# A change to a kernel

A Trainium2 kernel in raw Bass. Each change is traced through the code before it is run; then its result is given, and at the end why.

## The inputs

From the reference program:

~~~python
D_MODEL = 1024
BATCH = 1
SEQ = 256
DEPTH = 2
N_MIXERS = 2
Q_BLOCK = 128
ROPE_THETA = 10000.0
NORM_EPS = 1e-6
DIFF_HEAD_DIM = 64
DIFF_HEADS = D_MODEL // (2 * DIFF_HEAD_DIM)
DIFF_QK_WIDTH = DIFF_HEADS * 2 * DIFF_HEAD_DIM
DIFF_V_DIM = 2 * DIFF_HEAD_DIM
DIFF_V_WIDTH = DIFF_HEADS * DIFF_V_DIM
MLA_NOPE = 128
MLA_ROPE = 64
MLA_QK_DIM = MLA_NOPE + MLA_ROPE
MLA_V = 128
MLA_HEADS = D_MODEL // MLA_V
MLA_Q_LORA = 3 * D_MODEL // 8
MLA_KV_LORA = D_MODEL // 4
MLA_A_WIDTH = MLA_Q_LORA + MLA_KV_LORA + MLA_ROPE
N_GROUPS = 8
EXPERTS_PER_GROUP = 8
N_EXPERTS = N_GROUPS * EXPERTS_PER_GROUP
TOP_K = 2
EXPERT_FF = D_MODEL // 4
DEPTH_2 = 1
HEAD_DIM = 64
N_HEADS_SWA = D_MODEL // (2 * HEAD_DIM)
N_KV_SWA = max(1, N_HEADS_SWA // 4)
N_HEADS_FOX = D_MODEL // (2 * HEAD_DIM)
WINDOW = 128
BLOCK = 128
D_FF = ((8 * D_MODEL // 3 + 127) // 128) * 128
CONV_WIDTH = 3
EPS = 1e-6
NEG = -1e30
Q_A = N_HEADS_SWA * HEAD_DIM
KV_A = N_KV_SWA * HEAD_DIM
F_B = N_HEADS_FOX
def setup_inputs(seed=0):
    out = dict(first_inputs(seed))
    for name, value in second_inputs(seed + 1).items():
        if name != "x":
            out[name + "_2"] = value
    return out
def setup_inputs(seed=0):
    import zlib
    import numpy as np
    out = dict(_drawn_inputs(seed))
    spreads = {}
    factors = {'diff_lambda_k2': 4.106,
     'mla_q_a_norm': 5.603,
     'mla_kv_a_norm': 2.992,
     'mla_q_norm': 7.694,
     'mla_k_norm': 5.313,
     'moe_b_group': 3.882,
     'moe_b_expert': 3.93,
     'b_ada_2': 3.371,
     'g_attn_2': 7.717,
     'b_f_2': 3.42,
     'sinks_2': 170.309,
     'g_mlp_2': 4.803,
     'conv_b_2': 8.0}
    for name, (base, spread) in spreads.items():
        noise = np.random.default_rng([zlib.crc32(name.encode()), seed]).standard_normal(out[name].shape)
        drawn = base * np.exp(spread * noise) if base else spread * noise
        out[name] = __import__('jax').numpy.asarray(drawn.astype(out[name].dtype))
    for name, factor in factors.items():
        out[name] = (out[name] * factor).astype(out[name].dtype)
    return out
~~~

## The kernel

This version passes the check below. Parts that the changes do not touch are left out, as marked.

~~~python
import math
from contextlib import ExitStack
import numpy as np
import concourse.bass as bass
from concourse import mybir
ALU = mybir.AluOpType
ACT = mybir.ActivationFunctionType
F32 = mybir.dt.float32
I32 = mybir.dt.int32
AX = mybir.AxisListType.X
P = 128
S = 256
TT = S // P
D = 1024
DC = D // P
# ... lines 16 to 18 left out
NB = 512
RING = 12
# ... lines 21 to 27 left out
EXTRA = 4
# ... lines 29 to 33 left out
ROT = 64
MLA_Q, MLA_KV, MLA_QK, NOPE = 384, 256, 192, 128
# ... lines 36 to 39 left out
SPAN = 3 * P
# ... lines 41 to 69 left out
    diagonal, earlier = np.where(k <= q, q - k, FAR), np.where(q + P - k < WINDOW, q + P - k, FAR)
    dist = np.concatenate([diagonal, earlier, diagonal], 1)
    before = (np.arange(P)[:, None] < np.arange(P)[None, :]).astype(np.float32)
# ... lines 73 to 75 left out
KEPT = dict(ident=P, before=P, ones=P, rope=2 * TT * ROT, causal=SPAN)
LATER = dict(upto=P, dist=SPAN, experts=2 * P + 4 * E + 8)
def build(nc, t, out):
    with ExitStack() as ctx:
# ... lines 80 to 86 left out
        def sem(name):
            return Signal(ctx.enter_context(nc.semaphore(name)))
        counted_up = {}
        def shared(kind, total):
# ... lines 91 to 93 left out
            counted_up[kind][1] += total
# ... lines 95 to 97 left out
        hT = sb("hT", [P, DC, S])
# ... lines 99 to 102 left out
        pT = sb("pT", [P, 2 * SPAN])
# ... lines 104 to 109 left out
        ident, ones, before = at["ident"], at["ones"], at["before"]
        later = {}
        for name, width in LATER.items():
            later[name] = t["constants"][:, offset:offset + width]
# ... lines 114 to 134 left out
        eb = pT[:, 0:2 * FF].rearrange("p (b n) -> p b n", b=2)
        modrow = sb("modrow", [P, NB])
# ... lines 137 to 139 left out
        bank = [ctx.enter_context(nc.psum_tensor(f"bank{i}", [P, NB], F32)) for i in range(8)]
        mod_dram = nc.dram_tensor("mod_scratch", (6 * D,), F32, kind="Internal").ap()
        loaded = sem("loaded")
        unit_full = [sem(f"unit_full{i}") for i in range(RING + EXTRA)]
        unit_done = sem("unit_done")
        dve_step, pool_step = sem("dve_step"), sem("pool_step")
# ... lines 146 to 153 left out
        units = []
        cursor, filled, held = [0], [0] * (RING + EXTRA), [None] * (RING + EXTRA)
        def take(s, view=None, src=None):
            filled[s] += 1
            units.append((view, src, s, filled[s], held[s]))
            held[s] = len(units) - 1
            return held[s]
        def plan(view, src):
            cursor[0] += 1
            return take((cursor[0] - 1) % RING, view, src)
        def plan_experts():
            base = len(units)
# ... lines 166 to 169 left out
        def slot(u):
            s = units[u][2]
            return ring[:, s, :] if s < RING else BC[:, (s - RING) * UNIT:(s - RING + 1) * UNIT]
        def load_unit(sp, u):
            view, src, s, nth, earlier = units[u]
            if earlier is not None:
                sp.wait_ge(*unit_done(earlier + 1))
            sp.dma_start(view(slot(u)), src).then_inc(unit_full[s].sem, 16)
        def unit_here(pe, u):
            pe.wait_ge(*unit_full[units[u][2]](16 * units[u][3]))
        class Stage:
            tensor = vector = scalar = gpsimd = sync = staticmethod(lambda eng: None)
        def norm_stage(tile_ready, gain, shift=None, extra=(), late_root=False):
# ... lines 183 to 202 left out
            def turn(pe, tt):
                if late_root:
                    tile_ready(pe, tt)
                else:
                    pe.wait_ge(*scaled(tt + 1))
                rows = X if late_root else hn
                for c in range(DC):
                    i = nc.tensor.transpose(bank[4 + 2 * tt + c // 4][:, (c % 4) * P:(c % 4 + 1) * P],
                                            rows[:, tt, c:D:DC], ident)
                i.then_inc(turned.sem, 1)
            def evac(eng, tt, scalar):
# ... lines 214 to 216 left out
                for k in range(4):
                    c = k + 4 * scalar
                    dst, ps = hT[:, c, tt * P:(tt + 1) * P], bank[4 + 2 * tt + scalar][:, k * P:(k + 1) * P]
# ... lines 220 to 226 left out
                i.then_inc((out_a if scalar else out_v).sem, 1)
            def tile(pe, tt):
                pe.wait_ge(*out_v(tt + 1))
                pe.wait_ge(*out_a(tt + 1))
            def have_root(eng):
                eng.wait_ge(*rooted(TT))
# ... lines 233 to 244 stand in the diff
            products.product(pe, 1)
        def close_vector(dve, products, norm, first_added=True):
            if not first_added:
                products.add(dve, 0, 0)
            products.add(dve, 0, 1)
            norm.scale(dve, 0)
            products.add(dve, 1, 0)
            norm.evac(dve, 0, 0)
            products.add(dve, 1, 1)
            norm.scale(dve, 1)
            norm.evac(dve, 1, 0)
        def close_scalar(act, norm):
            for tt in range(TT):
                norm.square(act, tt)
                norm.evac(act, tt, 1)
        def close_vector_late(dve, products, norm, first_added=True):
# ... lines 261 to 264 left out
            norm.evac(dve, 0, 0)
            products.add(dve, 1, 1)
            norm.evac(dve, 1, 0)
        def close_tensor_short(pe, products, norm):
# ... lines 269 to 271 left out
            norm.turn(pe, 0)
        class OutStage:
            def __init__(self, blocks, add_to, heads_norm=None, gain=None):
                self.blocks, self.add_to, self.heads_norm, self.gain = blocks, add_to, heads_norm, gain
# ... lines 276 to 280 left out
            def turn_heads(self, pe, tt, g, heads_ready):
                heads_ready(pe, tt, g)
                for k in range(4):
                    c = 4 * g + k
                    i = nc.tensor.transpose(self.turn_bank(tt, g)[:, k * P:(k + 1) * P], hn[:, tt, c * P:(c + 1) * P], ident)
                i.then_inc(self.turned.sem, 1)
            def evac_heads(self, eng, tt, g):
                eng.wait_ge(*self.turned(2 * tt + g + 1))
                dst = hT[:, 4 * g:4 * g + 4, tt * P:(tt + 1) * P]
# ... lines 290 to 301 left out
            def pieces(self, pe, first, last):
                for k in range(first, last):
# ... lines 304 to 307 left out
                    u, view = self.blocks[n][1][g][0:2]
                    unit_here(pe, u)
                    i = nc.tensor.matmul(bank[2 + n][:, :], hT[:, c, 0:P], view(slot(u))[:, c % 4, :], start=(c == 0),
# ... lines 311 to 313 left out
            def product(self, pe, n):
                for u, view, cn, _ in self.blocks[n][1]:
                    unit_here(pe, u)
                    g = self.blocks[n][1].index((u, view, cn, False))
                    for c in range(4 * g, 4 * g + 4):
                        self.heads_in(pe, 1, c)
                        i = nc.tensor.matmul(bank[n][:, :], hT[:, c, P:S], view(slot(u))[:, c % 4, :], start=(c == 0),
                                             stop=(c == DC - 1))
                    i.then_inc(unit_done.sem, 1)
            def add(self, dve, tt, n):
                if tt == 0:
                    dve.wait_ge(*self.summed(n + 1))
                else:
                    dve.wait_ge(*unit_done(self.blocks[n][1][-1][0] + 1))
                self.add_to(tt, n, bank[2 * (1 - tt) + n][:, :]).then_inc(self.added.sem, 1)
            def ready(self, eng, tt):
                eng.wait_ge(*self.added(2 * (tt + 1)))
# ... lines 331 to 360 left out
                        self.heads_norm(dve, 0, 1)
                if i == (HEADS + 2 if self.heads_norm else HEADS):
                    self.evac_heads(dve, 0, 1)
                if i == 2 * HEADS - 1:
                    self.add(dve, 0, 0)
            def vector_end(self, dve):
# ... lines 367 to 373 stand in the diff
                return bank[sbanks[2 * (n % 2) + tt]]
            def last_unit(n):
                return blocks[n][1][-1][0]
            def tensor(pe):
                for n, (w, parts) in enumerate(blocks):
                    if n >= 2:
                        pe.wait_ge(*copied(2 * (n - 1)))
                    total = sum(p[2] for p in parts)
                    for tiles in ([(0,), (1,)] if n == 0 else [(0, 1)]):
                        if n == 0:
# ... lines 384 to 392 stand in the diff
                            if tiles[-1] == 1:
                                i.then_inc((unit_done if not keep else kept[0]).sem, 1)
            kept = [sem(name + "_kept")] if any(p[3] for b in blocks for p in b[1]) else [None]
            kept_of = {}
            count = 0
            for n, (w, parts) in enumerate(blocks):
                if parts[-1][3]:
                    count += 1
                    kept_of[n] = count
            def block_ready(eng, n):
                if n in kept_of:
                    eng.wait_ge(*kept[0](kept_of[n]))
                else:
                    eng.wait_ge(*unit_done(last_unit(n) + 1))
            def drain(eng):
                for n, (w, parts) in enumerate(blocks):
                    block_ready(eng, n)
                    for tt in range(TT):
                        evac(eng, n, tt, ps(n, tt)[:, 0:w]).then_inc(copied.sem, 1)
                    if fold:
                        fold(eng, n)
            st.tensor, st.drain, st.copied = tensor, drain, copied
            return st
        def square_units(w, ncols, order="(p c)", kc=DC, per=4, col0=0, nb=NB):
            src = w.rearrange("(p c) n -> p c n", c=kc) if order == "(p c)" else w.rearrange("(c p) n -> p c n", p=P)
            blocks = []
            for n0 in range(0, ncols, nb):
                wd = min(nb, ncols - n0)
                parts = []
                for c0 in range(0, kc, per):
                    cn = min(per, kc - c0)
                    def view(a, wd=wd, cn=cn):
                        return a[:, 0:cn * wd].rearrange("p (c n) -> p c n", c=cn)
                    u = plan(view, src[:, c0:c0 + cn, col0 + n0:col0 + n0 + wd])
                    parts.append((u, view, cn, False))
                blocks.append((wd, parts))
            return blocks
        def turn_stage(name, ready, jobs, scalar_only=False, fill_ready=None, bank0=4):
# ... lines 431 to 437 left out
            def tensor(pe):
                ready(pe)
                for f, fill in enumerate(fills):
# ... lines 441 to 444 left out
                    for k, (src, w, dst, scale) in enumerate(fill):
                        for tt in range(TT):
                            i = nc.tensor.transpose(bank[bank0 + f % 2][0:w, k * S + tt * P:k * S + (tt + 1) * P],
                                                    src(tt), ident)
                    i.then_inc(turned.sem, 1)
            def evac(eng, scalar):
                for f, fill in enumerate(fills):
# ... lines 452 to 454 left out
                    for k, (src, w, dst, scale) in enumerate(fill):
                        ps = bank[bank0 + f % 2][0:w, k * S:(k + 1) * S]
# ... lines 457 to 465 left out
            def vector(dve):
                evac(dve, False)
            def scalar(act):
                evac(act, True)
# ... lines 470 to 472 left out
            st.tensor, st.vector, st.scalar, st.ready = tensor, vector, scalar, done
            return st
        SC = BC[:, 8192:8192 + 6 * S].rearrange("p (b m s) -> p b m s", b=3, m=2)
        def attention_stage(name, ready, heads, scale, bias, out, filler=None, mix=False, sink=0, squares=None,
                            turned_in=pT, heads_ready=None, beside=None):
# ... lines 478 to 495 left out
            def tensor(pe):
                ready(pe)
# ... lines 498 to 509 left out
                def turn(i):
                    tt, h, w = place(i)
                    pe.wait_ge(*(mixed if mix else exped)(i + 1))
                    if i >= 1:
                        pe.wait_ge(*copied(i))
                    for m in range(outs):
                        for j in range(tt + 1):
                            x = nc.tensor.transpose(turn_bank[:, m * w + j * P:m * w + (j + 1) * P],
                                                    SC[:, i % 3, m, j * P:(j + 1) * P], ident)
                    x.then_inc(turned.sem, 1)
# ... lines 520 to 537 left out
                for i in range(items):
                    if i + ahead < items:
                        score(i + ahead)
                    turn(i)
# ... lines 542 to 652 left out
            st.tensor, st.vector, st.scalar, st.ready, st.masked = tensor, vector, scalar, done, masked
            return st
        n_loaded = [0]
        def start_sync(sp):
            def ld(dst, src, signal=loaded):
                sp.dma_start(dst, src).then_inc(signal.sem, 16)
# ... lines 659 to 669 stand in the diff
            ld(gains[:, 1, :, :], t["ffn_norm"].rearrange("l (p c) -> p l c", c=DC))
            ld(konst[:, P:], t["constants"][:, P:sum(KEPT.values())])
            ld(BC[:, 384:384 + ROT], t["diff_q_norm"][0].partition_broadcast(P))
            ld(BC[:, 448:448 + ROT], t["diff_k_norm"][0].partition_broadcast(P))
            for k, name in enumerate(("q1", "k1", "q2", "k2")):
                ld(BC[:, k * ROT:(k + 1) * ROT], t["diff_lambda_" + name][0].partition_broadcast(P))
            ld(ccol, t["c_2"].rearrange("a (p c) -> p (a c)", c=DC))
            ld(subln, t["diff_subln"].rearrange("a p -> p a"))
            ld(sinks, t["sinks_2"].partition_broadcast(P))
            ld(qk_gain[:, 0, :], t["mla_q_norm"][0].partition_broadcast(P))
            ld(qk_gain[:, 1, :], t["mla_k_norm"][0].partition_broadcast(P))
            ld(mla_gain[:, 0:3], t["mla_q_a_norm"].rearrange("a (p c) -> p (a c)", c=3))
            ld(mla_gain[:, 3:5], t["mla_kv_a_norm"].rearrange("a (p c) -> p (a c)", c=2))
            ld(mla_gain[:, 5:6], t["mla_q_norm"][0:1, 0:NOPE].rearrange("a p -> p a"))
            ld(mla_gain[:, 6:7], t["mla_k_norm"][0:1, 0:NOPE].rearrange("a p -> p a"))
            for layer in range(2):
                ld(router_b[:, layer, 0:GROUPS], t["moe_b_group"][layer].partition_broadcast(P))
                ld(router_b[:, layer, GROUPS:], t["moe_b_expert"][layer].partition_broadcast(P))
            ld(gains2[:, 0, :], t["g_attn_2"].rearrange("(p c) -> p c", c=DC))
            ld(gains2[:, 1, :], t["g_mlp_2"].rearrange("(p c) -> p c", c=DC))
            ld(f_bias, t["b_f_2"].partition_broadcast(P))
            assert n_loaded[0] == N_SMALL
        N_SMALL = 16 * 24
# ... lines 693 to 699 stand in the diff
        lam_exp = sem("lam_exp")
        lam_dot = sem("lam_dot")
        def have_small(eng):
            eng.wait_ge(*loaded(N_SMALL))
        n1 = norm_stage(lambda eng, tt: eng.wait_ge(*x_in[tt](16 * (2 - tt))), gains[:, 0, 0, :], extra=[(first, N_FIRST)],
                        late_root=True)
# ... lines 706 to 737 left out
        def copy_qkv(eng, n, tt, ps):
            n1.have_root(eng)
            return nc.scalar.activation(qkv[:, tt, n * NB:(n + 1) * NB], ps, ACT.Copy, scale=n1.rstd[:, tt:tt + 1])
# ... lines 741 to 743 left out
        def square_qk(act, n):
            if n >= 4:
                return
            for tt in range(TT):
                j = 2 * n + tt
                act.wait_ge(*p1.copied(j + 1))
# ... lines 750 to 757 stand in the diff
            sn1 = gtab[:, qk, 1, tt, 32:64].unsqueeze(1).broadcast_to([P, n_groups, 32])
            nc.vector.tensor_tensor(t1, x, cs, ALU.mult)
            nc.vector.tensor_tensor(t2[:, :, 0:32], x[:, :, 32:64], sn0, ALU.mult)
            dv.done(nc.vector.tensor_tensor(t2[:, :, 32:64], x[:, :, 0:32], sn1, ALU.mult))
            dv.done(nc.vector.tensor_tensor(t1, t1, t2, ALU.add))
        p1_qk = sem("p1_qk")
        def rope_vector(dve):
            for n in range(4):
                for tt in range(TT):
                    j = 2 * n + tt
                    x = qkv[:, tt, n * NB:(n + 1) * NB].rearrange("p (g d) -> p g d", d=ROT)
# ... lines 769 to 772 left out
                    t1 = rot1[:, 0, :].rearrange("p (g d) -> p g d", d=ROT)
                    t2 = rot1[:, 1, :].rearrange("p (g d) -> p g d", d=ROT)
                    rotate(dve, x, None, ROT, 8, n // 2, tt, t1, t2)
                    dve.wait_ge(*p1_rs(j + 1))
                    r = stat[:, 80 + 8 * (j % 2):88 + 8 * (j % 2)].unsqueeze(2).broadcast_to([P, 8, ROT])
                    dv.done(nc.vector.tensor_tensor(x, t1, r, ALU.mult))
# ... lines 779 to 785 left out
        qkT = BC[:, 0:8192].rearrange("p (j s) -> p j s", s=S)
# ... lines 787 to 792 left out
        t1 = turn_stage("t1", t1_ready, jobs)
        class Conditioning:
            def __init__(self, g0, g1, heads, at_bank):
                self.bank = bank[at_bank]
                w = t["w_ada_2"].rearrange("(p c) n -> p c n", c=DC)
                total = g1 - g0
                self.jobs = [[] for _ in range(heads)]
                self.copied = shared("mod_copied", total)
                self.stored = shared("mod_stored", 16 * total)
                self.total, self.g0 = total, g0
                for k in range(total * DC):
                    g, c = g0 + k // DC, k % DC
                    u = plan(lambda a: a, w[:, c, g * UNIT:(g + 1) * UNIT])
                    self.jobs[k * heads // (total * DC)].append((g, c, u))
            def tensor(self, pe, h):
                for g, c, u in self.jobs[h]:
                    if c == 0 and g > self.g0:
                        pe.wait_ge(*self.copied(g - self.g0))
                    unit_here(pe, u)
                    for q in range(4):
                        i = nc.tensor.matmul(self.bank[32 * q:32 * q + 32, :], cond_c[:, c:c + 1].broadcast_to([P, 32]),
                                             slot(u)[:, q * NB:(q + 1) * NB], start=(c == 0), stop=(c == DC - 1))
                    i.then_inc(unit_done.sem, 1)
            def scalar(self, act, h):
                for g, c, u in self.jobs[h]:
# ... lines 818 to 820 left out
                    act.wait_ge(*unit_done(u + 1))
# ... lines 822 to 827 left out
            def bank_read(self, eng):
                eng.wait_ge(*self.copied(self.total))
            def ready(self, eng):
                eng.wait_ge(*self.stored(16 * self.total))
# ... lines 832 to 839 left out
        def a1_ready(pe):
            t1.ready(pe)
            pe.wait_ge(*set_up(1))
            pe.wait_ge(*p1.copied(12))
# ... lines 844 to 863 left out
        def add_x(tt, n, ps):
            xs = X[:, tt, n * NB:(n + 1) * NB]
            return nc.vector.tensor_tensor(xs, xs, ps, ALU.add)
        def hT_lhs(c, tt):
            return hT[:, c, tt * P:(tt + 1) * P]
        o1 = OutStage(square_units(t["diff_w_out"][0], D, order="(c p)"), add_x, sub_norm, subln)
# ... lines 870 to 872 left out
        def moe(layer, name, x_ready, x_free, filler, after_norm=None):
            st = Stage()
            nrm = norm_stage(x_ready, gains[:, 1, layer, :], late_root=True)
            st.norm = nrm
# ... lines 877 to 919 left out
            xg = hT[:, :, :].rearrange("p c s -> p (c s)")[:, 0:DC * P].rearrange("p (c n) -> p c n", c=DC)
# ... lines 921 to 925 left out
            f_share_at, f_rows_at = BC[0:CAP, 6144:6144 + S], BC[0:CAP, 6400:6400 + D]
            f_share_2, f_table = BC[0:CAP, 7424:7424 + S], BC[:, 7680:7680 + 2 * TT * E]
            top = w[:, 48:50]
            equal, seen, e_logits = (w[:, a:a + 16].rearrange("p (t e) -> p t e", t=TT) for a in (0, 16, 32))
# ... lines 930 to 956 left out
            def tensor(pe):
# ... lines 958 to 1022 left out
                def block(b, m, kind, following, i=None):
                    n, u0 = kind.experts, base + m
                    def here(u):
                        s, nth = units[u][2:4]
                        pe.wait_ge(*unit_full[s](16 * nth if i is None else i * (16 * LOOPED) + 16 * nth))
                    tokens_in(b)
                    g = gate_up(kind.cap, [[slot(u0 + part * n + q) for q in range(n)] for part in range(2)])
                    for part in range(2):
                        for q in range(n):
                            here(u0 + part * n + q)
                        next(g).then_inc(unit_done.sem, n)
# ... lines 1034 to 1055 left out
                    next(g).then_inc(unit_done.sem, n)
# ... lines 1057 to 1112 left out
            def vector(dve):
# ... lines 1114 to 1220 left out
                def block(b, m, kind, following, i=None):
# ... lines 1222 to 1251 left out
                    nc.vector.tensor_copy(yrow[:, 0:NB], SIDE[0][:, :]).then_inc(rows_v.sem, 1)
# ... lines 1253 to 1256 left out
                over = dve.value_load(over_i[0:1, 0:1], min_val=0, max_val=S)
                with dve.If(over > 0):
# ... lines 1259 to 1266 left out
                    wait(nc.vector.scalar_tensor_tensor(out=f_col, in0=expert_no.unsqueeze(1).broadcast_to([P, TT, E]),
                                                        scalar=float(S), in1=excess, op0=ALU.mult, op1=ALU.add))
# ... lines 1269 to 1278 left out
                    with dve.Fori(0, E) as e:
                        with dve.Fori(0, WINDOWS) as k:
# ... lines 1281 to 1296 left out
                            nc.vector.tensor_copy(f_rows_at[:, 0:NB], SIDE[0][0:CAP, :])
                            nc.vector.tensor_copy(f_rows_at[:, NB:D], SIDE[1][0:CAP, :]).then_inc(f_rows.sem, 1)
            def scalar(act):
# ... lines 1300 to 1316 left out
                def block(b, m, kind, following, i=None):
# ... lines 1318 to 1326 left out
                    nc.scalar.activation(yrow[:, NB:D], SIDE[1][:, :], ACT.Copy).then_inc(rows_a.sem, 1)
# ... lines 1328 to 1333 left out
                over = act.value_load(over_i[0:1, 0:1], min_val=0, max_val=S)
# ... lines 1335 to 1340 left out
            def sync(sp):
                def load(m, w, expert, i=None):
                    u = base + m
                    s, earlier = units[u][2], units[u][4]
                    if m < RING or i is not None or m >= RING + EXTRA:
                        sp.wait_ge(*unit_done(earlier + 1 if i is None else i * (12 * PER) + (earlier + 1)))
                    expert_src = w[bass.ds(expert, 1), :, :].rearrange("e (p c) n -> p (e c n)", p=P)
                    sp.dma_start(slot(u), expert_src).then_inc(unit_full[s].sem, 16)
# ... lines 1349 to 1353 left out
                def ordered_block(m, kind, place, i=None):
                    load_block(m, kind, [sp.value_load(order_i[0:1, bass.ds(place + q, 1)] if i is not None else
                                                       order_i[0:1, place + q:place + q + 1], min_val=0, max_val=E - 1)
                                         for q in range(kind.experts)], i=i)
                x_free(sp)
# ... lines 1359 to 1361 left out
                sp.wait_ge(*ordered(1))
                ordered_block(18, PAIR, 0)
                with sp.Fori(0, LOOPED) as i:
# ... lines 1365 to 1368 left out
            def gpsimd(pool):
# ... lines 1370 to 1380 left out
                over = pool.value_load(over_i[0:1, 0:1], min_val=0, max_val=S)
# ... lines 1382 to 1391 left out
            st.product, st.add, st.ready = product, add, tile_done
            return st
        cond2 = Conditioning(1, 2, 8, 1)
        m1_base = len(units)
        m1 = moe(0, "m1", o1.ready, a1.ready, cond2)
        m1_units = (m1_base, m1_base + 3 * E)
        n2 = norm_stage(m1.ready, gains[:, 0, 1, :], late_root=True)
        A_WIDTH = MLA_Q + MLA_KV + ROT
        def copy_a(eng, n, tt, ps):
            n2.have_root(eng)
            return nc.scalar.activation(hn[:, tt, n * NB:n * NB + ps.shape[1]], ps, ACT.Copy, scale=n2.rstd[:, tt:tt + 1])
        pe_zeroed = sem("pe_zeroed")
        a_sq, a_rs = shared("sum_sq", 4), shared("sum_rs", 2)
        a_parts = [(0, MLA_Q), (MLA_Q, MLA_Q + MLA_KV)]
        def latent_scalar(act, k):
            a, b = a_parts[k]
            act.wait_ge(*pa.copied(2 * k + 2))
# ... lines 1409 to 1415 stand in the diff
                pool.wait_ge(*a_sq(2 * k + 2))
                r = stat[:, 448 + 2 * k:450 + 2 * k]
                po.done(nc.gpsimd.tensor_scalar(r, stat[:, 64 + 2 * k:66 + 2 * k], 1.0 / (b - a), EPS, ALU.mult, ALU.add))
                nc.gpsimd.tensor_tensor(r, r, half[:, 0:TT], ALU.pow).then_inc(a_rs.sem, 1)
        cT = BC[:, 8192:8192 + 5 * S].rearrange("p (c s) -> p c s", c=5)
        t3 = turn_stage("t3", lambda pe: pe.wait_ge(*pa.copied(2)),
# ... lines 1422 to 1424 left out
                        fill_ready=lambda pe, f: pe.wait_ge(*pa.copied(2 if f == 0 else 4)))
# ... lines 1426 to 1438 left out
        pq = project_stage("pq", lambda pe, tt: t3.ready(pe), lambda c, tt: cT[:, c, tt * P:(tt + 1) * P],
                           square_units(t["mla_w_qb"][0], 1536, kc=3, per=3, nb=2 * MLA_QK), copy_q,
# ... lines 1441 to 1443 left out
        for n in range(2):
            u = plan(lambda a: a.rearrange("p (c n) -> p c n", c=2), kv_src[:, :, n * 1024:(n + 1) * 1024])
            for hf in range(2):
                kv_blocks.append((NB, [(u, lambda a, hf=hf: a.rearrange("p (c n) -> p c n", c=2)[:, :, hf * NB:(hf + 1) * NB],
# ... lines 1448 to 1455 left out
        l_spare = (hn[:, :, :].rearrange("p t d -> p (t d)"), hT[:, :, :].rearrange("p c s -> p (c s)"))
# ... lines 1457 to 1466 left out
        pkv = project_stage("pkv", q_left, lambda c, tt: cT[:, 3 + c, tt * P:(tt + 1) * P], kv_blocks, copy_kv,
# ... lines 1468 to 1475 left out
        def heads_vector(dve):
            for tt in range(TT):
                nc.vector.tensor_copy(k_l[:, tt, :, NOPE:], hn[:, tt, MLA_Q + MLA_KV:A_WIDTH].unsqueeze(1)
# ... lines 1479 to 1499 left out
        nopeT = BC[:, 0:16 * S].rearrange("p (h k s) -> p h k s", h=HEADS, k=2)
        peT = BC[:, 16 * S:32 * S].rearrange("p (h k s) -> p h k s", h=HEADS, k=2)
# ... lines 1502 to 1509 left out
        def rotary_zero_gpsimd(pool):
            m1.ready(pool, 1)
            pool.wait_ge(*n2.rooted(TT))
            nc.gpsimd.memset(BC[ROT:P, 16 * S:32 * S], 0.0).then_inc(pe_zeroed.sem, 1)
        def l_turned(pe):
            pe.wait_ge(*pe_zeroed(1))
            t4q.ready(pe)
            t4k.ready(pe)
# ... lines 1518 to 1521 left out
        o2 = OutStage(square_units(t["mla_w_out"][0], D, order="(c p)"), add_x)
        a2 = attention_stage("a2", l_turned, [latent_head(h) for h in range(HEADS)], MLA_QK ** -0.5, causal_bias, o2)
        cond3 = Conditioning(2, 3, 8, 1)
        m2_base = len(units)
        m2 = moe(1, "m2", o2.ready, a2.ready, cond3, lambda pool: conditioning_gpsimd(pool))
# ... lines 1527 to 1530 left out
        def conditioning_gpsimd(pool):
            cond3.ready(pool)
# ... lines 1533 to 1545 left out
        n3 = norm_stage(m2.ready, modc[:, 1, :], shift=modc[:, 0, :], extra=[(mod_ready, 1)])
        z = A[:, 0:TT * HYB_IN].rearrange("p (t n) -> p t n", t=TT)
        QA, KA, VA, QB, KB, VB, FB = 0, 512, 640, 768, 1280, 1792, 2304
        in_src = t["w_in_2"].rearrange("(p c) n -> p c n", c=DC)
        def wide_unit(a):
            return a.rearrange("p (c n) -> p c n", c=DC)
        def z_unit(col):
            return plan(wide_unit, in_src[:, :, col:col + 2 * P])
        z_blocks = square_units(t["w_in_2"], 264, col0=VB + 2 * P)
        z_blocks.append((2 * P, [(z_unit(VB), wide_unit, DC, False)]))
        kv_unit = z_unit(KA)
        z_blocks.append((P, [(kv_unit, lambda a: wide_unit(a)[:, :, P:], DC, True)]))
# ... lines 1558 to 1564 stand in the diff
        z_out_v, z_out_a = sem("z_out_v"), sem("z_out_a")
        def z_left(eng, f):
            eng.wait_ge(*(z_out_a if f % 2 else z_out_v)(f // 2 + 1))
        def channel_bank(f):
            return bank[(2, 3, 0, 1, 2, 3, 2)[f]]
        def channel_block(pe, f, b):
            u = turned_units[f]
            unit_here(pe, u)
            w = wide_unit(slot(u))
            for c in range(DC):
                i = nc.tensor.matmul(channel_bank(f)[:, b * S:(b + 1) * S], w[:, c, b * P:(b + 1) * P],
                                     hT[:, c, :], start=(c == 0), stop=(c == DC - 1))
            if f == 0 or b == 1:
                i.then_inc(unit_done.sem, 1)
        def channels_tensor(pe):
            for f in range(5):
                if f < 4:
                    pe.wait_ge(*pz.copied(4 if f < 2 else 6))
# ... lines 1583 to 1607 left out
        def channels_evac(eng, f):
            eng.wait_ge(*unit_done(turned_units[f] + 1))
            ps = channel_bank(f)
            copy = (lambda dst, src: nc.scalar.activation(dst, src, ACT.Copy)) if f % 2 else nc.vector.tensor_copy
            pairs = ps[:, :].rearrange("p (j s) -> p j s", j=2)
            if f == 0:
                for kv in range(2):
                    for side in range(2):
                        i = copy(kT[side * ROT:(side + 1) * ROT, kv, :], ps[kv * ROT:(kv + 1) * ROT, 0:S])
# ... lines 1617 to 1623 left out
        fk = A[:, 5520:5520 + HEADS * S].rearrange("p (h s) -> p h s", h=HEADS)
# ... lines 1625 to 1630 left out
        fT = A[0:HEADS, 7568:7568 + S]
        def tables_gpsimd(pool):
            m2.ready(pool, 1)
            pool.wait_ge(*n3.rooted(TT))
            pool.dma_start(upto, later["upto"]).then_inc(table3.sem, 16)
            pool.dma_start(dist, later["dist"]).then_inc(table3.sem, 16)
        def forget_vector(dve):
            dve.wait_ge(*pz.copied(2))
# ... lines 1639 to 1653 left out
            nc.vector.tensor_copy(fT, bank[7][0:HEADS, 0:S]).then_inc(fx_rows.sem, 1)
# ... lines 1655 to 1671 left out
        def forget_turn(pe):
            pe.wait_ge(*fx_col(1))
            for tt in range(TT):
                i = nc.tensor.transpose(bank[7][0:HEADS, tt * P:(tt + 1) * P], f_sum[:, tt, :], ident)
            i.then_inc(fx_turned.sem, 1)
        def forget_spread(pe):
            pe.wait_ge(*fx_rows(1))
            for h in range(HEADS):
                i = nc.tensor.matmul(bank[4 + h // 2][:, (h % 2) * S:(h % 2 + 1) * S],
                                     ident[0:HEADS, h:h + 1].broadcast_to([HEADS, P]), fT, start=True, stop=True)
                if h % 2:
                    i.then_inc(fx_spread.sem, 1)
        def z_ready(pe):
            pe.wait_ge(*pz.copied(6))
# ... lines 1686 to 1699 left out
        pT3 = BC[:, 14 * S:20 * S]
        hbias = BC[:, 20 * S:24 * S].rearrange("p (b m s) -> p b m s", b=2, m=2)
# ... lines 1702 to 1726 left out
        scratch = [(pT[:, 0:NB], A[:, 7568:7568 + NB]), (BC[:, 7168:7168 + NB], BC[:, 7680:7680 + NB])]
# ... lines 1728 to 1736 left out
        def gated(k):
            def add(tt, n, ps):
                xs = X[:, tt, n * NB:(n + 1) * NB]
                product = scratch[k][n]
                dv.done(nc.vector.tensor_tensor(product, ps, gate_rows[k][:, n * NB:(n + 1) * NB], ALU.mult))
                return nc.vector.tensor_tensor(xs, xs, product, ALU.add)
            return add
        o3 = OutStage(square_units(t["w_out_2"], D, order="(c p)"), gated(0))
        a3 = attention_stage("a3", z_ready, [head_pair(h) for h in range(HEADS)], ROT ** -0.5, bias3, o3, sink=SWA_PAIRS,
                             turned_in=pT3, beside=forget_keys)
        n4 = norm_stage(o3.ready, modc[:, 3, :], shift=modc[:, 2, :])
        FB_ = DFF // P
        PAIRS = FB_ // 2
        up_src = t["w_up_2"].rearrange("(p c) n -> p c n", c=DC)
        down_src = t["w_down_2"].rearrange("(c p) n -> p c n", p=P)
        up_units = [[plan(lambda a: a.rearrange("p (c n) -> p c n", c=DC), up_src[:, :, c0 + j * 256:c0 + (j + 1) * 256])
                     for c0 in (DFF, 0)] for j in range(PAIRS)]
        down_units = [plan(lambda a: a.rearrange("p (c n) -> p c n", c=2), down_src[:, 2 * j:2 * j + 2, :])
                      for j in range(PAIRS)]
        hidT3 = BC[:, 0:FB_ * S].rearrange("p (b s) -> p b s", b=FB_)
# ... lines 1757 to 1762 left out
        raw_copied, raw_used, g_conv, g_exp, hid3 = (sem("raw_copied"), sem("raw_used"), sem("g_conv"), sem("g_exp"),
                                                     sem("hid3"))
        down_done, out_added = sem("down_done"), sem("out_added")
        def gate1_gpsimd(pool):
            m2.ready(pool, 1)
# ... lines 1768 to 1771 left out
        def gate2_gpsimd(pool):
            o3.ready(pool, 1)
            gate_gpsimd(pool, 1)
            pool.dma_start(g_fin, t["g_final_2"].partition_broadcast(P)).then_inc(fin_in.sem, 16)
        def mlp_tensor(pe):
            pe.wait_ge(*cw_in(64))
            n4.tile(pe, 0)
# ... lines 1779 to 1800 stand in the diff
                    for j in range(PAIRS):
                        u = down_units[j]
                        if tt == 0:
                            pe.wait_ge(*hid3(j + 1))
                            unit_here(pe, u)
                        w = units[u][0](slot(u))
                        for c in range(2):
                            for n in nb:
                                i = nc.tensor.matmul(bank[4 + 2 * tt + n][:, :], hidT3[:, 2 * j + c, tt * P:(tt + 1) * P],
                                                     w[:, c, n * NB:(n + 1) * NB], start=(j == 0 and c == 0),
                                                     stop=(j == PAIRS - 1 and c == 1))
                    i.then_inc(down_done.sem, 1)
        def mlp_scalar(act):
            for j in range(PAIRS):
                for h in range(2):
                    n = 2 * j + h
                    act.wait_ge(*unit_done(up_units[j][h] + 1))
                    if j >= 2:
                        act.wait_ge(*raw_used(n - 3))
                    nc.scalar.activation(raw[:, j % 2, h, :], bank[n % 4][:, :], ACT.Copy).then_inc(raw_copied.sem, 1)
                act.wait_ge(*g_conv(j + 1))
                nc.scalar.activation(ev, yv[:, 0, :, :], ACT.Exp, scale=-1.0).then_inc(g_exp.sem, 1)
        def mlp_vector(dve):
# ... lines 1824 to 1827 left out
            for j in range(PAIRS):
                for h in range(2):
                    dve.wait_ge(*raw_copied(2 * j + h + 1))
                    blocks = [((FB_ if h == 0 else 0) + 2 * j + b, raw[:, j % 2, h, b * S:(b + 1) * S], yv[:, h, b, :])
                              for b in range(2)]
                    for ch, x, y in blocks:
                        i = nc.vector.tensor_scalar(y, x, cw3[:, 2, ch:ch + 1], cw3[:, 3, ch:ch + 1], ALU.mult, ALU.add)
                    dv.done(i)
                    for back in (1, 2):
                        for ch, x, y in blocks:
                            i = nc.vector.scalar_tensor_tensor(out=y[:, back:], in0=x[:, 0:S - back],
# ... lines 1839 to 1879 left out
        def _(sp):
            def load(first, last):
                for u in range(first, last):
                    load_unit(sp, u)
            start_sync(sp)
            load(4, m1_units[0])
            m1.sync(sp)
            load(m1_units[1], m2_units[0])
            m2.sync(sp)
            load(m2_units[1], len(units))
            for tt in range(TT):
                sp.wait_ge(*result(tt + 1))
                sp.dma_start(out[0, tt * P:(tt + 1) * P, :], hn[:, tt, :]).then_inc(final_out.sem, 16)
            sp.wait_ge(*final_out(16 * TT))
        @block.gpsimd
        def _(pool):
            po.eng = pool
            po.done(nc.gpsimd.memset(half[:, :], -0.5))
            n1.root(pool)
# ... lines 1899 to 1901 left out
            n2.root(pool)
# ... lines 1903 to 1906 left out
            n3.root(pool)
            tables_gpsimd(pool)
            gate1_gpsimd(pool)
            bias_gpsimd(pool)
            n4.root(pool)
            gate2_gpsimd(pool)
# ... lines 1913 to 1918 stand in the diff
            setup_scalar(act)
            p1.drain(act)
            t1.scalar(act)
            a1.scalar(act)
            close_scalar(act, m1.norm)
            m1.scalar(act)
            close_scalar(act, n2)
            pa.drain(act)
# ... lines 1927 to 1932 left out
            close_scalar(act, m2.norm)
            m2.scalar(act)
            close_scalar(act, n3)
            pz.drain(act)
            forget_scalar(act)
            for f in (1, 3):
                channels_evac(act, f)
            a3.scalar(act)
            close_scalar(act, n4)
            mlp_scalar(act)
            last_scalar(act)
# ... lines 1944 to 1950 stand in the diff
            rope_vector(dve)
            t1.vector(dve)
            a1.vector(dve)
            close_vector_late(dve, o1, m1.norm)
            m1.vector(dve)
            close_vector_late(dve, m1, n2, first_added=False)
# ... lines 1957 to 1961 left out
            close_vector_late(dve, o2, m2.norm)
            m2.vector(dve)
            conditioning_vector(dve)
            close_vector(dve, m2, n3, first_added=False)
            forget_vector(dve)
            gate_vector(dve, 0)
            a3.vector(dve)
            close_vector(dve, o3, n4)
            mlp_vector(dve)
# ... lines 1971 to 1979 stand in the diff
            close_tensor(pe, o1, m1.norm)
            m1.tensor(pe)
            close_tensor_short(pe, m1, n2)
            pa.tensor(pe)
            t3.tensor(pe)
            pq.tensor(pe)
# ... lines 1986 to 1989 left out
            close_tensor(pe, o2, m2.norm)
            m2.tensor(pe)
            close_tensor_short(pe, m2, n3)
            pz.tensor(pe)
            channels_tensor(pe)
            a3.tensor(pe)
            close_tensor(pe, o3, n4)
            mlp_tensor(pe)
INPUTS = ["x", "attn_norm", "ffn_norm", "diff_w_in", "diff_q_norm", "diff_k_norm", "diff_lambda_q1",
          "diff_lambda_k1", "diff_lambda_q2", "diff_lambda_k2", "diff_subln", "diff_w_out", "mla_w_a",
# ... lines 2000 to 2003 left out
def kernel(**inputs):
# ... lines 2005 to 2008 left out
    for name in INPUTS:
        a = np.ascontiguousarray(inputs[name])
        arrays["in_" + name] = a
        tensors[name] = nc.dram_tensor("in_" + name, a.shape, mybir.dt.from_np(a.dtype), kind="ExternalInput").ap()
    arrays["in_constants"] = shape_constants()
    tensors["constants"] = nc.dram_tensor("in_constants", arrays["in_constants"].shape, F32,
                                          kind="ExternalInput").ap()
    out = nc.dram_tensor("out_0", (1, S, D), F32, kind="ExternalOutput").ap()
# ... lines 2017 to 2019 left out
~~~

## The check

Each version is built for the chip and then run in the instruction-level simulator with its race detector on. The run must end, and the outputs must be finite and agree with the reference within bounds. A version can fail by a data race, a semaphore race, a deadlock, NaN or inf, wrong values, a read of memory that it has not written, or a refusal by the build. The simulator fills memory that was never written with NaN and refuses most reads of bytes that still belong to an earlier tile.

## Change 1, to the kernel above

~~~diff
--- before.py
+++ after.py
@@ -233,12 +233,6 @@
             st.square, st.root, st.scale, st.turn, st.evac, st.tile = square, root, scale, turn, evac, tile
             st.rooted, st.have_root, st.rstd = rooted, have_root, rstd
             return st
-        def turned_tile(norm):
-            def ready(pe, tt):
-                if tt == 1:
-                    norm.turn(pe, 1)
-                norm.tile(pe, tt)
-            return ready
         def close_tensor(pe, products, norm):
             products.product(pe, 0)
             norm.turn(pe, 0)
@@ -367,7 +361,7 @@
                 if self.heads_norm:
                     self.heads_norm(dve, 1, 1)
                 self.evac_heads(dve, 1, 1)
-        def project_stage(name, ready, lhs, blocks, evac, fold=None, sbanks=(0, 1, 2, 3)):
+        def project_stage(name, ready, lhs, blocks, evac, fold=None, sbanks=(0, 1, 2, 3), turn_next=None, parted=None):
             st = Stage()
             copied = shared("product_copied", TT * len(blocks))
             def ps(n, tt):
@@ -384,9 +378,17 @@
                             ready(pe, tiles[0])
                         seen = 0
                         for u, view, cn, keep in parts:
-                            unit_here(pe, u)
+                            split = parted if parted and n == 0 and tiles[0] == 0 and seen == 0 else None
+                            if split:
+                                pe.wait_ge(*split(16))
+                            else:
+                                unit_here(pe, u)
                             for tt in tiles:
                                 for c in range(cn):
+                                    if split and c == cn // 2:
+                                        unit_here(pe, u)
+                                    if turn_next and n == 0 and tt == 0 and seen + c == total - 2:
+                                        turn_next(pe)
                                     i = nc.tensor.matmul(ps(n, tt)[:, 0:w], lhs(seen + c, tt), view(slot(u))[:, c, :],
                                                          start=(seen + c == 0), stop=(seen + c == total - 1))
                             seen += cn
@@ -659,11 +661,12 @@
                 if signal is loaded:
                     n_loaded[0] += 16
             x = t["x"][0].rearrange("(t p) d -> p t d", p=P)
-            ld(ident, t["constants"][:, 0:P], x_in[0])
             ld(X[:, 0, :], x[:, 0, :], x_in[0])
+            view, src = units[0][0:2]
+            ld(view(slot(0))[:, 0:2, :], src[:, 0:2, :], first_half_in)
             ld(gains[:, 0, :, :], t["attn_norm"].rearrange("l (p c) -> p l c", c=DC), first)
-            for u in range(2):
-                load_unit(sp, u)
+            ld(view(slot(0))[:, 2:4, :], src[:, 2:4, :], unit_full[0])
+            load_unit(sp, 1)
             ld(X[:, 1, :], x[:, 1, :], x_in[1])
             for u in range(2, 4):
                 load_unit(sp, u)
@@ -693,7 +696,7 @@
         first = sem("first")
         N_FIRST = 16
         x_in = [sem(f"x_in{tt}") for tt in range(TT)]
-        cleared = sem("cleared")
+        cleared, first_half_in = sem("cleared"), sem("first_half_in")
         w_in = t["diff_w_in"][0]
         in_blocks = square_units(w_in, 3072)
         set_up = sem("set_up")
@@ -750,8 +753,8 @@
                 if j >= 2:
                     act.wait_ge(*p1_ss(j - 1))
                 nc.scalar.activation(sq1[:, j % 2, :], qkv[:, tt, n * NB:(n + 1) * NB], ACT.Square).then_inc(p1_sq.sem, 1)
-        p1 = project_stage("p1", turned_tile(n1), lambda c, tt: hT[:, c, tt * P:(tt + 1) * P], in_blocks, copy_qkv,
-                           square_qk)
+        p1 = project_stage("p1", n1.tile, lambda c, tt: hT[:, c, tt * P:(tt + 1) * P], in_blocks, copy_qkv,
+                           square_qk, turn_next=lambda pe: n1.turn(pe, 1), parted=first_half_in)
         def rotate(dve, x, g, w, n_groups, qk, tt, t1, t2):
             cs = gtab[:, qk, 0, tt, :].unsqueeze(1).broadcast_to([P, n_groups, ROT])
             sn0 = gtab[:, qk, 1, tt, 0:32].unsqueeze(1).broadcast_to([P, n_groups, 32])
@@ -1409,7 +1412,8 @@
             for tt in range(TT):
                 nc.scalar.activation(BC[:, k * 1024 + tt * 512:k * 1024 + tt * 512 + b - a], hn[:, tt, a:b], ACT.Square,
                                      accum_out=stat[:, 64 + 2 * k + tt:65 + 2 * k + tt]).then_inc(a_sq.sem, 1)
-        pa = project_stage("pa", turned_tile(n2), hT_lhs, square_units(t["mla_w_a"][0], A_WIDTH), copy_a, latent_scalar)
+        pa = project_stage("pa", n2.tile, hT_lhs, square_units(t["mla_w_a"][0], A_WIDTH), copy_a, latent_scalar,
+                           turn_next=lambda pe: n2.turn(pe, 1))
         def latent_gpsimd(pool):
             pool.wait_ge(*pe_zeroed(1))
             for k, (a, b) in enumerate(a_parts):
@@ -1558,7 +1562,7 @@
         z_at = (VB + 2 * P, VB, VA)
         def copy_z(eng, n, tt, ps):
             return nc.scalar.activation(z[:, tt, z_at[n]:z_at[n] + ps.shape[1]], ps, ACT.Copy)
-        pz = project_stage("pz", turned_tile(n3), hT_lhs, z_blocks, copy_z)
+        pz = project_stage("pz", n3.tile, hT_lhs, z_blocks, copy_z, turn_next=lambda pe: n3.turn(pe, 1))
         kT = BC[:, 0:6 * S].rearrange("p (j s) -> p j s", s=S)
         qT = BC[:, 6 * S:14 * S].rearrange("p (j s) -> p j s", s=S)
         turned_units = [kv_unit] + [z_unit(col) for col in (QA, QA + 2 * P, QB, QB + 2 * P, KB, KB + 2 * P)]
@@ -1779,22 +1783,29 @@
             for k in range(4):
                 i = nc.tensor.transpose(bank[4][:, k * 64:k * 64 + 2 * FB_], cw_rows[:, k, :], ident[0:2 * FB_, 0:2 * FB_])
             i.then_inc(cw_turned3.sem, 1)
-            for j in range(PAIRS):
-                for h in range(2):
-                    n = 2 * j + h
-                    if n >= 4:
-                        pe.wait_ge(*raw_copied(n - 3))
-                    u = up_units[j][h]
-                    unit_here(pe, u)
-                    w = units[u][0](slot(u))
-                    for t0, t1 in ([(0, P), (P, S)] if n == 0 else [(0, S)]):
-                        if n == 0:
-                            turned_tile(n4)(pe, t0 // P)
-                        for b in range(2):
-                            for c in range(DC):
-                                i = nc.tensor.matmul(bank[n % 4][:, b * S + t0:b * S + t1], w[:, c, b * P:(b + 1) * P],
-                                                     hT[:, c, t0:t1], start=(c == 0), stop=(c == DC - 1))
-                    i.then_inc(unit_done.sem, 1)
+            def up(n, b, t0, t1):
+                w = units[up_units[n // 2][n % 2]][0](slot(up_units[n // 2][n % 2]))
+                for c in range(DC):
+                    i = nc.tensor.matmul(bank[n % 4][:, b * S + t0:b * S + t1], w[:, c, b * P:(b + 1) * P],
+                                         hT[:, c, t0:t1], start=(c == 0), stop=(c == DC - 1))
+                return i
+            for n in range(2):
+                if n == 1:
+                    o3.ready(pe, 1)
+                unit_here(pe, up_units[0][n])
+                for b in range(2):
+                    if n == 1 and b == 1:
+                        n4.turn(pe, 1)
+                    up(n, b, 0, P)
+            n4.tile(pe, 1)
+            for n in range(2 * PAIRS):
+                if n >= 4:
+                    pe.wait_ge(*raw_copied(n - 3))
+                if n >= 2:
+                    unit_here(pe, up_units[n // 2][n % 2])
+                for b in range(2):
+                    i = up(n, b, P if n < 2 else 0, S)
+                i.then_inc(unit_done.sem, 1)
             pe.wait_ge(*cw_out(1))
             for tt in range(TT):
                 for nb in ([(0, 1)] if tt == 0 else [(0,), (1,)]):
@@ -1913,6 +1924,7 @@
             last_gpsimd(pool)
         @block.scalar
         def _(act):
+            act.dma_start(ident, t["constants"][:, 0:P]).then_inc(x_in[0].sem, 16)
             for tt in range(TT):
                 n1.square(act, tt)
                 n1.evac(act, tt, 1)
@@ -1944,7 +1956,7 @@
         @block.vector
         def _(dve):
             dv.eng = dve
-            nc.vector.memset(hT[:, 0:2, :], 0.0).then_inc(cleared.sem, 1)
+            nc.vector.memset(pT[:, 0:NB], 0.0).then_inc(cleared.sem, 1)
             for tt in range(TT):
                 n1.evac(dve, tt, 0)
             setup_vector(dve)
@@ -1971,9 +1983,12 @@
         @block.tensor
         def _(pe):
             pe.wait_ge(*cleared(1))
+            def multiply_cleared():
+                nc.tensor.matmul(bank[3][:, :], pT[:, 0:P], pT[:, 0:NB], start=True, stop=True)
             for _ in range(2):
-                nc.tensor.matmul(bank[7][:, :], hT[:, 0, 0:P], hT[:, 0:2, :].rearrange("p c s -> p (c s)"), start=True, stop=True)
+                multiply_cleared()
             n1.turn(pe, 0)
+            multiply_cleared()
             p1.tensor(pe)
             t1.tensor(pe)
             a1.tensor(pe)
~~~

### Trace

1. The hunks in order:
 - `turned_tile` is removed.
 - `project_stage` gains `turn_next` and `parted`.
 - `start_sync` drops the `ident` load and splits unit 0 into two halves on `first_half_in` and `unit_full[0]`.
 - `first_half_in` is created.
 - p1, pa and pz take `norm.tile` as ready and issue `turn(pe, 1)` mid-product (banks 6, 7).
 - `mlp_tensor` reorders the first two up units (banks 0, 1) and adds `o3.ready(pe, 1)`.
 - The Activation queue issues the `ident` DMA on `x_in[0]`.
 - The Vector memset moves from hT to `pT[:, 0:NB]`.
 - The warm-up matmuls read pT, write bank 3, and a third follows `n1.turn(pe, 0)`.

2. Does `x_in[0]` still mean both transfers landed? The n1 wait is `x_in[tt](16 * (2 - tt))`, so 32 for tt=0. The increments are 16 from the Activation queue (`ident`) and 16 from SP (X tile 0). Only the total 32 releases, which needs every part of both transfers. The Trainium skill's page on DMA warns that intermediate values of a shared semaphore prove nothing. Here the wait is on the full sum, so queue order does not matter. Tile 1 waits for 16 from one DMA; PE already passed 32 in `turn(pe, 0)`, which covers `ident`. A DMA from the Activation queue is legal. Closed.

3. Unit 0. `view(slot(0))` is [P, 4, 512]; the halves are [:, 0:2, :] and [:, 2:4, :], with matching source slices. The first gives `first_half_in` 16, the second gives `unit_full[0]` 16. `filled[0]` is 1, so `unit_here` waits for 16, from exactly one DMA. The next load into slot 0 has `earlier` set and waits `unit_done`, so no later increment can mix in. `ld` counts `n_loaded` only when `signal is loaded`; the `ident` load used `x_in[0]`, so the assert on `N_SMALL` is unaffected. `load_unit(sp, 1)`, then units 2 and 3, then `load(4, ...)` covers every unit once.

4. PE side of the split for p1, n=0, tiles (0,): seen=0 gives `split = first_half_in`, wait 16. c=0 and 1 read the first half. At c=2, `cn // 2` = 2, so `unit_here` runs before the second half is read. The second part has seen=4, so an ordinary `unit_here`. Tiles (1,) find split None and wait `unit_here` again, already satisfied. Could another wait on this unit be missing? None; both halves are covered before their first read.

5. `turn_next` position. total is 8 for p1, pa (704 columns as 512 and 192) and pz's first block (264 columns), in parts of 4. `seen + c == 6` occurs once, with tt=0, in the second part at c=2. The remaining matmuls are c=6 and c=7 into bank 0. The transposes go to `bank[4 + 2 * tt + c // 4]` = banks 6 and 7. Do they disturb the open accumulation in bank 0? The Trainium skill's PSUM page limits the clearing to the output's own bank, so bank 0 keeps its partial sum. The local `i` in `turn` does not replace the product's `i`, and the increment under `tiles[-1] == 1` remains.

6. Can the earlier turn block? For p1 it waits `x_in[1]`, which SP issues after unit 1 without a wait on PE. For pa it waits `m1.ready(pe, 1)`, fed by Vector adds whose products precede pa in the PE order. For pz it waits `scaled(2)`; `close_vector` does `products.add(dve, 1, 1)` then `norm.scale(dve, 1)`. That needs roots and squares, and of PE's turns the Activation stream needs only `turn(0)` before `square(1)`. Nothing there waits for pz's bank 0. The evacuation then writes hT columns P:S, while the remaining c=6, 7 matmuls read columns 0:P. No overlap. `n.tile(pe, 1)` still waits `out_v(2)` and `out_a(2)` before tile 1.

7. `mlp_tensor`, bank 0. `close_tensor` ends with product(pe, 1); o3's tile 1 sums sit in banks 0 and 1, since `bank[2 * (1 - tt) + n]` with tt=1 is `bank[n]`. In `close_vector`, `products.add(dve, 1, 0)` precedes `norm.evac(dve, 0, 0)`, and PE passes `n4.tile(pe, 0)`, so bank 0 is read before up(0, ...) writes it. The cw transposes into bank 4 also follow that tile wait.

8. Bank 1: up(1, 0, 0, P) now comes before tile 1 is turned. Would it collide with add(1, 1)? `o3.ready(pe, 1)` waits `added(4)`, all four adds, before the write. That closes it. `n4.turn(pe, 1)` then waits `scaled(2)` and writes banks 6 and 7.

9. Groups within banks 0 and 1. Order in bank 0: columns 0:128, 256:384, then after `n4.tile(pe, 1)` 128:256 and 384:512. Each run of eight c values finishes before the next `start`. A `start` clears bits, not data, so completed columns survive. The same holds in bank 1.

10. Counts in the main loop. n=0 and 1: no new `unit_here`, already waited; one increment each, in unit order, after all four quarters. n=2 and 3 use banks 2, 3, whose adds precede `out_v(1)`. n=4 waits `raw_copied(1)`, bank 0 again; the last n, 2*PAIRS-1, waits `raw_copied(2*PAIRS-4)`. Activation's `unit_done(up_units[j][h] + 1)` still follows the last matmul of each unit. Deadlock check: PE's early waits depend only on Vector, GPSIMD and Activation closing work and on SP's unit loads, none on up products.

11. Warm-up matmuls. pT is [P, 768]; columns 0:512 are zeroed before `cleared`, which PE awaits. Output is 512 fp32 columns, one bank. Bank 3 is next written by p1 n=1, tt=1 with start, on PE itself; matmuls complete in program order. The third matmul is after `turn(0)`, when hT tile 0 may be under evacuation, yet it reads pT rather than hT. Could someone write pT meanwhile? Printed pT users (`eb`, a1's `turned_in`, `scratch`) come after p1. `setup_vector` follows `n1.evac(dve, 1, 0)`, which waits for turn(1), later on PE. The junk target of `square` and some GPSIMD setup are in lines left out, so not shown.

12. `turned_tile` has no printed user left. hT's removed memset fed only the warm-up, since the evacuations write all 8 chunks.

13. Weighed: the riskiest new access is the bank 1 write in the MLP before tile 1 is turned, closed by `o3.ready(pe, 1)`. The split unit is closed by `unit_here` at c=2. No fault appears in the printed lines; the residue is unseen use of pT at the start. The forecast is a pass.

Verdict before the run: it passes the check (chance of passing: 85 in 100).

### Result

The version passed the check. It also gave the right result on a Trainium2 chip.

## Why change 1 passed

A near version failed with a data race:

~~~text
PsumBankConflict: PSUM bank conflict (core 0): PE WRITE(bank1) and the earlier DVE READ(bank1) both use PSUM bank 1, partitions 0-31, and nothing orders them: the earlier instruction is DVE instruction #1282 and engine PE is only synchronized with DVE instructions through #1281.
Prior Instruction I-5147 : DVE TensorTensor wait:S[unit_done]>=452 out=[dt.float32@A_set+7568:[[8192, 128], [1, 512]]] in=[dt.float32@bank1_set:[[512, 128], [1, 512]], dt.float32@BC_set+6656:[[10240, 128], [1, 512]]] op=AluOpType.mult  update:S[dve_step]++1
[cut]
~~~

From that version to this one:

~~~diff
--- before.py
+++ after.py
@@ -1791,4 +1791,6 @@
                 return i
             for n in range(2):
+                if n == 1:
+                    o3.ready(pe, 1)
                 unit_here(pe, up_units[0][n])
                 for b in range(2):
~~~

The place most easily broken is bank 1 in the MLP. The change lets the tensor engine run `up(n, b, 0, P)` for both n = 0 and n = 1 before `n4.tile(pe, 1)`. `up` writes `bank[n % 4]`, so n = 1 starts bank 1 early. That bank still holds o3's tile 1 sums, because `add` reads `bank[2 * (1 - tt) + n]`, which for tt = 1, n = 1 is bank 1.

Bank 0 is covered by `n4.tile(pe, 0)`: in `close_vector`, `products.add(dve, 1, 0)` stands before `norm.evac(dve, 0, 0)`. `products.add(dve, 1, 1)` stands after that evacuation, so the tile wait says nothing of bank 1.

The line that holds it is `o3.ready(pe, 1)` under `if n == 1:`, which waits `self.added(2 * (tt + 1))`, that is 4 adds. The near version lacks just these two lines. Its message names a PE write of bank 1 against DVE #1282, a multiply reading bank 1 (the `gated` product), with PE synchronized only through #1281.

The rule is in the message and in the PSUM page: two engines on one bank and quadrant must be ordered; the page says the hardware does not stall and raises an error. The chip run reported is of the passing version; the near version on a chip: not run.

The trace in hindsight. The forecast was right. Step 8 decided it: it asked whether up(1, 0, 0, P) meets add(1, 1) and closed it with `o3.ready(pe, 1)`, which the near version's message confirms.

Step 10 is right in "n=2 and 3 use banks 2, 3, whose adds precede `out_v(1)`": banks 2 and 3 are o3's tile 0 sums, and both adds do precede it, so that part stands; its "all four quarters" is two early and two late runs of eight, also right. 

Step 11 rested on left-out lines for early users of pT; the pass and the chip run settle that doubt for this version.

To carry over. When matmuls are moved ahead of a wait, check for each PSUM bank they write that the last read by another engine is ordered before them; a wait that covers one bank's read need not cover the next bank's, as bank 0 and bank 1 show here.
